# A change to a kernel

A Trainium2 kernel in Tile. Each change is traced through the code before it is run; then its result is given, and at the end why.

## The inputs

From the reference program:

~~~python
D_MODEL = 1024
BATCH = 1
SEQ = 1024
DEPTH = 1
GRID_W = 64
CTX_LEN = 256
LRU_WIDTH = 1280
LRU_BLOCKS = 16
LRU_BLOCK = LRU_WIDTH // LRU_BLOCKS
LRU_CONV = 4
LRU_C = 8.0
RWKV_HEAD = 64
RWKV_WIDTH = 1024
RWKV_HEADS = RWKV_WIDTH // RWKV_HEAD
LORA_W = 64
LORA_A = 64
LORA_G = 160
RWKV_IN = 3 * RWKV_WIDTH + 2 * LORA_W + 2 * LORA_A + LORA_G
N_IN = 2 * LRU_WIDTH + RWKV_IN + 2 * D_MODEL
D_FF = ((8 * D_MODEL // 3 + 255) // 256) * 256
RMS_EPS = 1e-6
GN_EPS = 64e-5
L2_EPS = 1e-12
kernel_name = 'hybrid_rglru_rwkv7_prefix_block'
~~~

The reference program's inputs, by name, type and shape:

~~~text
x: float32 [1, 1024, 1024]
c: float32 [1, 1024]
ctx: float32 [1, 256, 1024]
c_ctx: float32 [1024]
norm_mix_g: float32 [1, 1024]
norm_ffn_g: float32 [1, 1024]
w_mod: float32 [1, 1024, 6144]
b_mod: float32 [1, 6144]
w_in: float32 [1, 1024, 8096]
lru_conv_w: float32 [1, 2, 4, 1280]
lru_conv_b: float32 [1, 2, 1280]
lru_wa: float32 [1, 2, 16, 80, 80]
lru_ba: float32 [1, 2, 1280]
lru_wx: float32 [1, 2, 16, 80, 80]
lru_bx: float32 [1, 2, 1280]
lru_lambda: float32 [1, 2, 1280]
w_o_lru: float32 [1, 1280, 1024]
rwkv_mu: float32 [1, 2, 3488]
rwkv_w0: float32 [1, 2, 1024]
rwkv_w2: float32 [1, 2, 64, 1024]
rwkv_a0: float32 [1, 2, 1024]
rwkv_a2: float32 [1, 2, 64, 1024]
rwkv_g2: float32 [1, 160, 1024]
rwkv_k_k: float32 [1, 1024]
rwkv_k_a: float32 [1, 1024]
rwkv_r_k: float32 [1, 16, 64]
rwkv_ln_g: float32 [1, 1024]
rwkv_ln_b: float32 [1, 1024]
w_o_rwkv: float32 [1, 1024, 1024]
w_out: float32 [1, 1024, 1024]
w_ffn_in: float32 [1, 1024, 5632]
w_ffn_out: float32 [1, 2816, 1024]
norm_final_g: float32 [1024]
~~~

## The kernel

This version passes the check below. Parts that the changes do not touch are left out, as marked.

~~~python
import math
from contextlib import ExitStack
import concourse.bass as bass
import concourse.tile as tile
from concourse import mybir
from concourse._compat import with_exitstack
F32 = mybir.dt.float32
F32R = mybir.dt.float32r
AF = mybir.ActivationFunctionType
ALU = mybir.AluOpType
AX = mybir.AxisListType
PSUM = bass.MemoryType.PSUM
DRAM = bass.MemoryType.DRAM
P = 128
D = 1024
KD = D // P
SEQ = 1024
CTX = 256
T = SEQ + CTX
GRID_W = 64
ROWS = SEQ // GRID_W
LRU = 1280
LBLK = 16
LB = 80
NH = 16
NU = 2 * NH
NSTEP = T // 32
DFF = 2816
KF = DFF // P
# ... lines 30 to 32 left out
RMS_EPS = 1e-6
GN_EPS = 64e-5
L2_EPS = 1e-12
LAT = ((0, 512), (512, 512))
CTXS = ((SEQ, CTX),)
SEGS = LAT + CTXS
UX0, UY0, R0, K0, V0, WD0, AD0, GD0, GL0, GR0 = 0, 10, 20, 28, 36, 44, 45, 46, 47, 55
NOSYNC = mybir.DependencyInfo(mybir.DependencyClass.NoSync, mybir.DependencyReason.DATA)
class Ctx:
    act_last = None
    nheld = 0
    def act(self, *a, **b):
        ins = self.nc.scalar.activation(*a, **b).ins
        if self.act_last is not None:
            self.tc.add_manual_dep(ins, self.act_last, NOSYNC, reason="table order")
        self.act_last = ins.name
def bcast(ap, axis, n):
    a = ap.unsqueeze(axis)
    shape = list(a.shape)
    shape[axis] = n
    return a.to_broadcast(shape)
def split(nc, hi, lo, src, eng=None):
    nc.scalar.copy(hi, src)
    (eng or nc.vector).tensor_tensor(lo, src, hi.bitcast(F32), ALU.subtract)
def split2(nc, hi, lo, src, eng=None):
    nc.vector.tensor_copy(hi, src)
    (eng or nc.vector).tensor_tensor(lo, src, hi.bitcast(F32), ALU.subtract)
def load_split(k, src, n, tag, eng=None):
    nc = k.nc
    raw = k.wpool.tile([P, n], F32, name="wraw_" + tag, tag="wraw", bufs=k.wbufs[0])
    k.wlast = nc.sync.dma_start(raw, src).ins.name
    hi = k.wpool.tile([P, n], F32R, name="whi_" + tag, tag="whi", bufs=k.wbufs[1])
    lo = k.wpool.tile([P, n], F32R, name="wlo_" + tag, tag="wlo", bufs=k.wbufs[1])
    split(nc, hi, lo, raw, eng)
    return hi, lo
def mm3(nc, out, wh, wl, xh, xl, first, last):
    nc.tensor.matmul(out, wh, xh, start=first, stop=False)
    nc.tensor.matmul(out, wh, xl, start=False, stop=False)
    nc.tensor.matmul(out, wl, xh, start=False, stop=last)
def rstd_all(k, pool, psum, src, n, tag, bufs=2):
    nc = k.nc
    sq = pool.tile([P, KD, n], F32, name="sq_" + tag, tag="sq", bufs=bufs)
# ... lines 75 to 77 left out
    ss = psum.tile([P, 512], F32, name="ss_" + tag, tag="ss", bufs=k.ssbufs)
    nc.tensor.matmul(ss[:, 0:n], k.ones, sq[:, 0], start=True, stop=True)
    rt = pool.tile([P, n], F32, name="rt_" + tag, tag="rt", bufs=2)
    nc.scalar.activation(rt, ss[:, 0:n], AF.Sqrt, bias=k.eps_rms, scale=1.0 / D)
    rs = pool.tile([P, n], F32, name="rs_" + tag, tag="rstd", bufs=5)
    nc.vector.reciprocal(rs, rt)
    return rs
def modulated(k, pool, src, rs, n, gs, sh, hi, lo, tag, aside=()):
    nc = k.nc
    for kk in range(KD):
        t = pool(kk) if callable(pool) else pool.tile([P, n], F32, name=f"mt_{tag}_{kk}", tag="mt", bufs=4)
        if kk in aside:
            nc.scalar.activation(t, src[:, kk], AF.Identity, scale=gs[:, kk:kk + 1])
            nc.gpsimd.tensor_tensor(t, t, rs, ALU.mult)
        else:
            nc.vector.scalar_tensor_tensor(t, src[:, kk], gs[:, kk:kk + 1], rs, ALU.mult, ALU.mult)
        nc.scalar.activation(hi[:, kk], t, AF.Identity, bias=sh[:, kk:kk + 1])
        nc.vector.scalar_tensor_tensor(lo[:, kk], t, sh[:, kk:kk + 1], hi[:, kk].bitcast(F32), ALU.add, ALU.subtract)
def in_order(k, dma):
    if k.dma_last is not None:
        k.tc.add_manual_dep(dma.ins, k.dma_last, NOSYNC, reason="order")
    k.dma_last = dma.ins.name
def adaln_pe(k, pool, psum, t, cs):
    nc = k.nc
    wm = pool.tile([P, 2, D], F32, name=f"wm{t}", tag="wm", bufs=2)
    in_order(k, nc.sync.dma_start(wm, k.A["w_mod"][t:t + 2].rearrange("t p f -> p t f")))
    ps = psum.tile([P, 2, 2], F32, name=f"psmod{t}", tag="psmod", bufs=2)
    for i in range(2):
        for kk in range(KD):
            nc.tensor.matmul(ps[:, i], wm[:, i, kk * P:(kk + 1) * P], k.csil[:, kk], start=(kk == 0), stop=(kk == KD - 1))
    nc.vector.tensor_tensor(k.modv[:, t:t + 2], ps, bcast(k.bmod[:, t:t + 2], 2, 2), ALU.add)
def adaln_dve(k, pool, csb, t, cs, n=2):
    nc = k.nc
    wm = pool.tile([P, n, D], F32, name=f"wmt{t}", tag="wmt", bufs=2 if n > 1 else 1)
    in_order(k, nc.sync.dma_start(wm, k.A["w_modT"][t - 8:t - 8 + n].rearrange("t p f -> p t f")))
    for i in range(n):
        for c in cs:
            scr = wm[:, i]
            if c < len(cs) - 1:
                scr = pool.tile([P, D], F32, name=f"scr{t}_{i}_{c}", tag="scr", bufs=1)
            nc.vector.scalar_tensor_tensor(scr, wm[:, i], 1.0, csb[:, c], ALU.mult, ALU.mult, accum_out=k.modv[:, t + i, c:c + 1])
    for c in cs:
        nc.vector.tensor_tensor(k.modv[:, t:t + n, c], k.modv[:, t:t + n, c], k.bmod[:, t:t + n], ALU.add)
def silu_rows(k, pool, n):
    csb = pool.tile([P, n, D], F32, name="csb")
    k.nc.sync.dma_start(csb, bcast(k.A["c_rows"][0:n], 0, P))
    k.nc.scalar.activation(csb, csb, AF.Silu)
    return csb
def small(k, name, shape, pool=None):
    t = (pool or k.cpool).tile(shape, F32, name="c_" + name)
    k.nc.sync.dma_start(t, k.A[name])
    return t
def phase0(k):
# ... lines 131 to 137 left out
    k.ones = k.cpool.tile([P, P], F32, name="ones")
    nc.gpsimd.memset(k.ones, 1.0)
    k.eps_rms = k.cpool.tile([P, 1], F32, name="eps_rms")
    nc.gpsimd.memset(k.eps_rms, RMS_EPS)
    k.eps_gn = k.cpool.tile([P, 1], F32, name="eps_gn")
    nc.gpsimd.memset(k.eps_gn, GN_EPS)
    k.csil = k.cpool.tile([P, KD, 2], F32, name="csil")
    nc.scalar.activation(k.csil, cc, AF.Silu)
    k.modv = k.cpool.tile([P, 48, 2], F32, name="modv")
ASIDE = (3, 6)
P0ORDER = "x0 w0 x1 w1 w2 w3 x2 x3 x4".split()
def phase0_h(k):
    nc, A = k.nc, k.A
    with k.tc.tile_pool(name="p0", bufs=1) as pool, k.tc.tile_pool(name="ps0", bufs=1, space=PSUM) as ps:
# ... lines 152 to 154 left out
        for what in P0ORDER:
# ... lines 156 to 159 left out
            else:
                xs[s] = pool.tile([P, KD, 256], F32, name=f"xt{s}")
                in_order(k, nc.sync.dma_start(xs[s], A["ctxT"] if s == 4 else A["xT"][:, :, s * 256:(s + 1) * 256]))
                rs[s] = rstd_all(k, pool, ps, xs[s], 256, f"x{s}", 1)
        gs = k.cpool.tile([P, 2, KD], F32, name="gs_mix")
        sh = k.cpool.tile([P, 2, KD], F32, name="sh_mix")
# ... lines 166 to 171 left out
def inproj(k, m, ps, segs, mt=P, src=None):
    nc = k.nc
    src = k.A["w_in"][m] if src is None else src
    outs = [(ps.tile([P, 512], F32, name=f"pin{m}_{c}", tag="in", bufs=k.inbufs)[0:mt, 0:w], c, w) for c, w in segs]
    for f in range(2):
        n = KD // 2 * mt
        raw = k.wpool.tile([P, n], F32, name=f"wraw{m}_{f}", tag="wraw", bufs=2)
        nc.sync.dma_start(raw, src[:, f * n:(f + 1) * n])
        hi = k.wpool.tile([P, n], F32R, name=f"whi{m}_{f}", tag="whi", bufs=2)
        lo = k.wpool.tile([P, n], F32R, name=f"wlo{m}_{f}", tag="wlo", bufs=2)
# ... lines 182 to 193 left out
def phase_ux(k):
    nc = k.nc
    k.inbufs = 3
    with k.tc.tile_pool(name="pux", bufs=1) as pool, k.tc.tile_pool(name="psux", bufs=2, space=PSUM) as ps, \
            k.tc.tile_pool(name="pl1", bufs=1) as k.lpool1, k.tc.tile_pool(name="plru", bufs=4) as lp:
# ... lines 199 to 203 left out
        for m in range(10):
            outs = inproj(k, UX0 + m, k.psin, SEGS)
            u = pool.tile([P, T], F32, name=f"ux{m}", tag="ux")
            ul = u[:, 0:SEQ].rearrange("p (r c) -> p r c", c=GRID_W)
            for q in range(2):
                nc.scalar.copy(ul[:, :, 32 * q:32 * q + 32], outs[q][0].rearrange("p (c r) -> p r c", r=ROWS))
            nc.scalar.copy(u[:, SEQ:T], outs[2][0])
            nc.sync.dma_start(k.ux_d[m * P:(m + 1) * P, :], u)
            while done < LYIELD * (m * P // (2 * LT)) - 4:
# ... lines 213 to 216 left out
        for q in range(n):
# ... lines 218 to 221 left out
            for j in range(KD * q // n, KD * (q + 1) // n):
                outs = inproj(k, V0 + j, k.psin, SEGS)
                with k.tc.high_priority(offset=1500):
                    zv = pool.tile([P, T], F32, name=f"zv{j}", tag="ux")
                    shift(k, zv, held(k, outs, VEV), V0 + j - R0)
                v_rows(k, pool, ps, zv, j)
        for _ in bg:
# ... lines 229 to 231 left out
NFILL = 15
VEV = 2
INLO = 1
POFF = 400
def plain(k, start=0):
    jobs = [(UY0 + i, k.uy_d, i) for i in range(10)]
    jobs += [(GL0 + i, k.gl_d, i) for i in range(8)] + [(GR0 + i, k.gr_d, i) for i in range(8)]
    for m, dst, i in jobs[start:]:
        for o, c, w in inproj(k, m, k.psin, LAT):
            u = k.evp.tile([P, 512], F32, name=f"ev{m}_{c}", tag="ev", bufs=EVB)
            k.nc.scalar.copy(u, o)
            k.nc.sync.dma_start(dst[i * P:(i + 1) * P, c:c + w], u)
        yield
def prio_next(k, g, off):
    with k.tc.high_priority(offset=off):
        next(g, None)
def lru_consts(k):
# ... lines 249 to 256 left out
    w = k.lpool0.tile([LT, 5] + n[1:], F32, name="lt", tag="lt", bufs=1)
# ... lines 258 to 270 left out
    k.cpos = k.lpool1.tile(n, F32, name="cpos")
    nc.vector.scalar_tensor_tensor(k.cpos, p, 2.0, ab, ALU.mult, ALU.add)
    nc.vector.tensor_scalar(k.cpos, k.cpos, 8.0, None, ALU.mult)
    k.cneg = k.lpool1.tile(n, F32, name="cneg")
    nc.vector.tensor_scalar(k.cneg, k.cpos, -1.0, None, ALU.mult)
LT = 120
NT = 11
LQ = (CTXS[0], LAT[0], LAT[1])
LORD = ((0, 1, 2), (0, 2, 1))
LYIELD = 24
LRB = dict(lup=5, lxc=4, lg0=5, lg1=4, la=10, lh=4, ll=4, lst=4, gw=3, gwr=1, lho=1)
def lru_tiles(k, pool, ps):
    nc, act = k.nc, k.act
    def tile_(nm, tag, shape=(LT, 512), dt=F32):
        return pool.tile(list(shape), dt, name=nm, tag=tag, bufs=LRB[tag])
    rows = lambda t: min(LT, LRU - t * LT)
    def weights(t, d):
        gw = tile_(f"gw{t}_{d}", "gw", (LT, 3, 2 * LT), F32R)
        r = slice(0, rows(t))
        raw = tile_(f"gwr{t}_{d}", "gwr", (LT, 2, 2 * LT))
        nc.sync.dma_start(raw, k.A["lru_w"][t, d])
        nc.scalar.copy(gw[r, 0], raw[r, 0])
        nc.vector.tensor_tensor(gw[r, 1], raw[r, 0], gw[r, 0].bitcast(F32), ALU.subtract)
        if rows(t) == LT:
            nc.scalar.activation(gw[:, 2], raw[:, 1], AF.Identity, scale=k.lsel[:, 0:1])
            nc.vector.scalar_tensor_tensor(gw[:, 2], raw[:, 1], k.lsel[:, 1:2], gw[:, 2].bitcast(F32), ALU.mult, ALU.add)
        return gw
    def conv(p, d, q):
# ... lines 299 to 301 left out
        for t in ts(p):
# ... lines 303 to 314 left out
            for j in range(3):
                nc.vector.scalar_tensor_tensor(xc, tap(j), k.lcw[r, t, d, j:j + 1], xc, ALU.mult, ALU.add)
            out.append(xc)
        return out
    def gates(p, d, q, xcs, gws):
        w = LQ[q][1]
        hl = []
        for t, xc in zip(ts(p), xcs):
# ... lines 323 to 325 left out
            nc.vector.tensor_tensor(lo, xc, hi.bitcast(F32), ALU.subtract)
            hl.append((hi, lo))
        out = []
        for i, t in enumerate(ts(p)):
# ... lines 330 to 332 left out
            if rows(t) == LT:
                st = tile_(f"lst{t}_{d}_{q}", "lst", dt=F32R)[:, 0:w]
                c = slice(0, 40) if i == 0 else slice(80, LT)
                for x, y in enumerate((0, 1, 0)):
                    nc.sync.dma_start(st[40 * x:40 * x + 40].bitcast(F32), hl[1 - i][y][c].bitcast(F32))
                passes.append((2, st))
            pg = ps.tile([LT, 2, 512], F32, name=f"pg{t}_{d}_{q}", tag="pg", bufs=2)
            for g in range(2):
                for x, (v, m) in enumerate(passes):
                    nc.tensor.matmul(pg[r, g, 0:w], gw[r, v, g * LT:g * LT + rows(t)], m, start=(x == 0), stop=(x == len(passes) - 1))
            z = []
            for g, b in enumerate((k.lba, k.lbx)):
                y = tile_(f"lg{g}{t}_{d}_{q}", f"lg{g}")[r, 0:w]
                act(y, pg[r, g, 0:w], AF.Sigmoid, bias=b[r, t, d:d + 1])
                z.append(y)
            out.append([xcs[i]] + z)
        return out
    def rates(p, d, q, cur):
        w = LQ[q][1]
        for i, t in enumerate(ts(p)):
            r = slice(0, rows(t))
            xc, z, gi = cur[i]
            a = tile_(f"la{t}_{d}_{q}", "la")[r, 0:w]
            nc.gpsimd.tensor_tensor(gi, gi, xc, ALU.mult)
            act(a, z, AF.Exp, scale=k.cneg[r, t, d:d + 1])
            nc.gpsimd.tensor_tensor(xc, a, a, ALU.mult)
            act(z, z, AF.Tanh, scale=k.cpos[r, t, d:d + 1])
            nc.vector.scalar_tensor_tensor(z, xc, 1.0, z, ALU.add, ALU.mult)
            cur[i] = (a, z, gi)
    last, held_h, ho = {}, {}, {}
    def finish(p, d, q, cur):
        for a, s, gi in cur:
            act(s, s, AF.Sqrt)
        for i, t in enumerate(ts(p)):
            a, s, gi = cur[i]
            r, w = slice(0, rows(t)), LQ[q][1]
# ... lines 369 to 385 left out
    gws = None
    for n, u in enumerate(units):
        p, d, q = u
        if q == 0:
# ... lines 390 to 402 left out
KBB = 2
INDVE = 1
# ... lines 405 to 417 left out
def held(k, outs, n):
    out = []
    for i, (p, c, w) in enumerate(outs):
        if i < n:
            t = k.evp.tile([P, 512], F32, name=f"held{k.nheld}", tag="ev", bufs=EVB)[:, 0:w]
            k.nheld += 1
            k.nc.scalar.copy(t, p)
            p = t
        out.append((p, c, w))
    return out
def mu_consts(k):
    nc = k.nc
    k.mu = small(k, "mu", [P, 27, 2], k.hpool)
    k.mu2 = small(k, "mu2", [LORA_G2, 2], k.hpool)
    for n, mu, sh in (("cmu", k.mu, [P, 27]), ("cmu2", k.mu2, [LORA_G2, 1])):
        c = k.hpool.tile(sh, F32, name=n)
        flat = mu if len(mu.shape) == 3 else bcast(mu, 1, 1)
        nc.vector.tensor_reduce(c, flat, AX.X, ALU.add)
        nc.vector.tensor_scalar(c, c, -1.0, 1.0, ALU.mult, ALU.add)
        setattr(k, n, c)
def a2_consts(k):
    nc = k.nc
    k.blk2 = small(k, "blk2", [P, 2], k.c2pool)
    k.rkblk = small(k, "rkblk", [P, KD, 2], k.c2pool)
    k.kk_k = small(k, "rwkv_k_k", [P, KD], k.c2pool)
    k.ka = small(k, "rwkv_k_a", [P, KD], k.c2pool)
    k.ka1 = k.c2pool.tile([P, KD], F32, name="ka1")
    nc.vector.tensor_scalar(k.ka1, k.ka, -1.0, 1.0, ALU.mult, ALU.add)
    k.w0 = small(k, "rwkv_w0", [P, 2, KD], k.c2pool)
    k.a0 = small(k, "rwkv_a0", [P, 2, KD], k.c2pool)
def kk_norm(k, pool, ps, zk, u, parts):
    nc = k.nc
    ss = ps.tile([P, 8, 2], F32, name=f"kss{u}", tag="aux")
    for o, n, j in parts:
        sq = k.prep.tile([P, 512], F32, name=f"ksq{u}_{o}", tag="ksq", bufs=2)
        nc.scalar.activation(sq[:, 0:n], zk[:, o:o + n], AF.Square, scale=k.kk_k[:, j:j + 1])
        for t in range(n // P):
            nc.tensor.matmul(ss[:, o // P + t], sq[:, t * P:(t + 1) * P], k.blk2, start=True, stop=True)
    rt = k.prep.tile([P, 8, 2], F32, name=f"krt{u}", tag="krt", bufs=1)
    nc.scalar.activation(rt, ss, AF.Sqrt)
    nc.vector.tensor_scalar(rt, rt, L2_EPS, None, ALU.max)
    rr = k.prep.tile([P, 8, 2], F32, name=f"krr{u}", tag="krr", bufs=1)
    nc.vector.reciprocal(rr, rt)
    kk = pool.tile([P, SEQ], F32, name=f"kk{u}", tag="kk", bufs=2)
    for o, n, j in parts:
        rx = k.prep.tile([P, 4, 2, 64], F32, name=f"krx{u}_{o}", tag="ksq", bufs=2)
        nc.scalar.copy(rx[:, 0:n // P], bcast(rr[:, o // P:o // P + n // P], 3, 64))
        pb = ps.tile([P, 512], F32, name=f"kpb{u}_{o}", tag="aux")
        for t in range(n // P):
            nc.tensor.transpose(pb[:, t * P:(t + 1) * P], rx[:, t].rearrange("p a b -> p (a b)"), k.ident)
        nc.vector.scalar_tensor_tensor(kk[:, o:o + n], zk[:, o:o + n], k.kk_k[:, j:j + 1], pb[:, 0:n], ALU.mult, ALU.mult)
    return kk
def v_rows(k, pool, ps, zv, j):
    nc = k.nc
    for o, n in SEGS:
        nt = n // P
        vt = pool.tile([P, 4, P], F32, name=f"vt{j}_{o}", tag="vt")
        pv = ps.tile([P, 4, P], F32, name=f"pv{j}_{o}", tag="aux", bufs=1)
        for t in range(nt):
            nc.tensor.transpose(pv[:, t], zv[:, o + t * P:o + (t + 1) * P], k.ident)
        nc.scalar.copy(vt[:, 0:nt], pv[:, 0:nt])
        nc.sync.dma_start(k.v_d.rearrange("(t p) c -> p t c", p=P)[:, o // P:o // P + nt, j * P:(j + 1) * P], vt[:, 0:nt])
def step_of(d, c):
    lat = SEQ // 32
    c = c + 8 if c < lat else c - lat
    return c if d == 0 else (7 - c if c < 8 else 47 - c)
def steps(ap, d, c, n, by=1, base=0):
    a = step_of(d, c) - base
    return ap[a::(by if d == 0 else -by)][0:n]
def wkv_operands(k, pool, ps, u, zr, zk, kk, ws, bc):
    nc = k.nc
    n = 256
    def place(i):
        return (4 * u + i, SEQ) if u < 2 else (u - 2, i * n)
    def gates(i):
# ... lines 493 to 496 left out
        for d in range(2):
            G = k.gpad[d][k.gturn % 2]
            lo_, hi_ = (0, 64) if d == 0 else (1, 65)
            pz = ps.tile([P, 2, n], F32, name=f"pz{j}_{o}_{d}", tag="pz", bufs=1)
            for g in range(2):
                for w in (wh, wl):
                    nc.tensor.matmul(pz[:, g], w[:, g, d], k.lora[g][d][:, sl], start=(w is wh), stop=(w is wl))
            k.act(G[:, :, lo_:hi_], pz[:, 0].rearrange("p (a b) -> p a b", b=64), AF.Sigmoid, bias=k.w0[:, d, j:j + 1])
            a = pool.tile([P, n], F32, name=f"av{j}_{o}_{d}", tag="av", bufs=4)
# ... lines 506 to 509 left out
            else:
                nc.vector.tensor_tensor_scan(f, k.reset[:, 0:260], f, 0.0, ALU.mult, ALU.add)
            Gs.append(G)
            as_.append(a)
        k.gturn += 1
        return Gs, as_
    def operands(i, Gs, as_):
# ... lines 517 to 521 left out
        tl = lambda nm, d, b=4: pool.tile([P, n], F32, name=f"{nm}{j}_{o}_{d}", tag=nm, bufs=b)
        kds, kms = [], []
        def store(t, dst, d):
            for c in range(2):
                u0 = d * NH + 2 * j
                nc.sync.dma_start(steps(dst, d, o // 32 + c, 4, 2, base)[:, :, u0:u0 + 2].rearrange("e r h i -> r e (h i)"),
                                  t[64 * c:64 * c + 64])
        for d in range(2):
# ... lines 530 to 533 left out
            em = pool.tile([P, 4, 65], F32, name=f"em{j}_{o}_{d}", tag="em", bufs=4)
# ... lines 535 to 538 left out
            (nc.gpsimd if 0 in POOLOPS else nc.vector).tensor_tensor(kd, kd, zk[:, sl], ALU.mult)
            kds.append(kd)
            kb = pool.tile([P, 4, 2, 2, 32], F32, name=f"kb{j}_{o}_{d}", tag="kb", bufs=KBB)
            kr = pool.tile([P, 4, 2, 2, 32], F32, name=f"kr{j}_{o}_{d}", tag="kr", bufs=3)
            c16 = lambda t: t.rearrange("p (a b) -> p a b", b=32)
            o16 = lambda t, x: t[:, :, :, x].rearrange("p e c s -> p (e c) s")
            (nc.gpsimd if 2 in POOLOPS else nc.vector).tensor_tensor(o16(kb, 0), c16(kd), c16(ep), ALU.mult)
            nc.vector.scalar_tensor_tensor(a, kk[:, sl], -1.0, a, ALU.mult, ALU.mult)
            (nc.gpsimd if 1 in POOLOPS else nc.vector).tensor_tensor(o16(kb, 1), c16(a), c16(ep), ALU.mult)
            s3 = lambda t: t.rearrange("p (e c s) -> p e c s", c=2, s=32)
            e3 = lambda w: em[:, :, w].rearrange("p e (c s) -> p e c s", s=32)
            nc.gpsimd.tensor_tensor(kr[:, :, :, 1], s3(kk[:, sl]), e3(inc), ALU.mult)
            if lat:
                nc.gpsimd.tensor_tensor(kr[:, :, :, 0], s3(zr[:, sl]), e3(ex), ALU.mult)
            else:
                nc.gpsimd.memset(kr[:, :, :, 0], 0.0)
            for h in range(2):
                nc.sync.dma_start(steps(k.skb_d[not lat][:, 0:64], d, o // 32, 8, 1, base)[:, :, d * NH + 2 * j + h].rearrange("s p f -> p s f"),
                                  kr[64 * h:64 * h + 64].rearrange("p e c x s -> p (e c) (x s)"))
            kt = pool.tile([P, 4, P], F32, name=f"kt{j}_{o}_{d}", tag="kt", bufs=2)
            pt = ps.tile([P, 4, P], F32, name=f"pkt{j}_{o}_{d}", tag="aux")
            for e in range(4):
                nc.tensor.transpose(pt[:, e], kb[:, e].rearrange("p c x s -> p (c x s)"), k.ident)
            nc.scalar.copy(kt, pt)
            store(kt, k.ska_d[not lat], d)
            kms.append((kb, kr))
        pm = ps.tile([P, 2, 2, 4, 64], F32, name=f"pm{j}_{o}", tag="pm", bufs=1)
        for d, (kb, kr) in enumerate(kms):
            for e in range(4):
                for c in range(2):
                    for h in range(2):
                        r = slice(64 * h, 64 * h + 64)
                        nc.tensor.matmul(pm[64 * c:64 * c + 64, h, d, e], kb[r, e, c].rearrange("p x s -> p (x s)"),
                                         kr[r, e, c].rearrange("p x s -> p (x s)"), start=True, stop=True)
            for c in range(2):
                g = slice(64 * d + 32 * c, 64 * d + 32 * c + 32)
                nc.scalar.copy(bc[g, :, 4 * i:4 * i + 4].rearrange("s t e h -> s h e t"), pm[64 * c + 32:64 * c + 64, :, d, :, 32:64])
            km = pool.tile([P, 4, 2, 64], F32, name=f"km{j}_{o}_{d}", tag="km", bufs=2)
            nc.vector.tensor_tensor(km, pm[:, :, d].rearrange("p h e i -> p e h i"), bcast(bcast(k.msk[:, d], 1, 2), 1, 4), ALU.mult)
            store(km.rearrange("p e h i -> p e (h i)"), k.skb_d[not lat][:, 64:P], d)
        if lat:
            nc.gpsimd.tensor_tensor(kds[0], kds[0], kds[1], ALU.add)
            nc.gpsimd.tensor_tensor(kds[0], kds[0], zr[:, sl], ALU.mult)
            pbn = ps.tile([P, 2, 2], F32, name=f"pbn{j}_{o}", tag="aux")
            for t in range(2):
                nc.tensor.matmul(pbn[:, t], kds[0][:, t * P:(t + 1) * P], k.rkblk[:, j], start=True, stop=True)
            nc.vector.tensor_copy(k.bonus[:, o // P:o // P + 2, j], pbn)
    for grp in ((0, 1), (2, 3)):
# ... lines 587 to 590 left out
def wkv_inverse(k, pool, bcs):
    nc = k.nc
    n, u0 = len(bcs), bcs[0][0]
    bpt = pool.tile([P, n, 32, 32], F32, name=f"bp{u0}", tag="bp", bufs=BPB)
    for i, (u, bc) in enumerate(bcs):
        nc.vector.transpose(bpt[0:64, i], bc[0:64])
        nc.vector.transpose(bpt[64:P, i, :, ::-1], bc[64:P, ::-1, :])
    X = pool.tile([P, n, 32, 32], F32, name=f"X{u0}", tag="X", bufs=XB)
    nc.gpsimd.memset(X, 0.0)
    nc.gpsimd.memset(X.rearrange("p n a b -> p n (a b)")[:, :, ::33], 1.0)
    yield
    for t in range(31):
        m = 31 - t
        tmp = pool.tile([P, 512], F32, name=f"it{u0}_{t}", tag="itmp", bufs=1)
# ... lines 605 to 610 left out
    xos = pool.tile([P, n, 32, 32], F32, name=f"xo{u0}", tag="bp", bufs=BPB)
    for i, (u, _) in enumerate(bcs):
        ctx = u < 2
        xo = xos[:, i]
# ... lines 615 to 628 left out
def gate(k, pool, pin, ps):
    nc = k.nc
    sub = lambda out, a, b: nc.vector.tensor_tensor(out, a, b.bitcast(F32), ALU.subtract)
    z, z2 = [k.zrp.tile([mt, SEQ], F32, name=f"gd{mt}", tag="zr", bufs=2) for mt in (P, LORA_G2)]
    shift(k, z, held(k, inproj(k, GD0, pin, LAT), GEV), GD0 - R0)
    k.act(z, z, AF.Sigmoid)
    zh, zl = [[pool.tile([P, 512], F32R, name=f"gz{t}{i}", tag=t, bufs=2) for i in range(2)] for t in ("km", "kt")]
# ... lines 636 to 639 left out
    zs = pool.tile([P, SEQ], F32R, name="gzs", tag="bc", bufs=2)
# ... lines 641 to 645 left out
    raw = pool.tile([P, D], F32, name="g2raw", tag="zk", bufs=2)
    nc.sync.dma_start(raw, k.A["rwkv_g2"][0:P])
    gl2, gx2 = [pool.tile([P, 2, 512], F32R, name="g2" + n, tag="kk", bufs=2) for n in "ls"]
    gs = []
    for i in range(2):
        c = slice(i * 512, i * 512 + 512)
        gh, gl, gx = pool.tile([P, 512], F32R, name=f"g2h{i}", tag="kb", bufs=KBB), gl2[:, i], gx2[:, i]
        split2(nc, gh, gl, raw[:, c])
        r2 = k.prep.tile([LORA_G2, 512], F32, name=f"g2r{i}", tag="ksq", bufs=2)
# ... lines 655 to 657 left out
        for x in (1, 3):
            sub(gx[q[x]], r2, gx[q[0]])
        gs.append((gh, gl, gx))
    for t in range(8):
        s = slice(t * P, (t + 1) * P)
        for c, (gh, gl, gx) in enumerate(gs):
            pg = (ps.tile([P, 512], F32, name=f"pgate{t}_{c}", tag="aux") if GAUX else pin.tile([P, 512], F32, name=f"pgate{t}_{c}", tag="in", bufs=k.inbufs))
            for i, (x, g) in enumerate(((zh[t // 4], gh), (zh[t // 4], gl), (zl[t // 4], gh), (zs, gx))):
                nc.tensor.matmul(pg, x[:, s if x is zs else slice(t % 4 * P, t % 4 * P + P)], g, start=(i == 0), stop=(i == 3))
            for h, tag in enumerate(("ep", "em")):
                e = pool.tile([P, 260], F32, name=f"gate{t}_{c}_{h}", tag=tag, bufs=4)[:, 0:256]
                nc.scalar.copy(e, pg[:, h * 256:h * 256 + 256])
                nc.sync.dma_start(k.gate_d[s, c * 512 + h * 256:][:, 0:256], e)
def lora_inputs(k, cp, pool, pin):
    nc = k.nc
    k.lora = []
    for g, m in enumerate((WD0, AD0)):
        outs = inproj(k, m, pin, SEGS)
        x = [cp.tile([P, T], F32R, name=f"lora{g}_{d}") for d in range(2)]
        for o, n, t, w, zp in ((0, SEQ, "zr", SEQ, k.zrp), (SEQ, CTX, "ksq", 512, k.prep)):
            z = zp.tile([P, w], F32, name=f"lz{g}_{o}", tag=t, bufs=2)[:, 0:n]
# ... lines 679 to 682 left out
            for d in range(2):
                a, b = [slice(64 * i, 64 * i + 64) for i in (d, 1 - d)]
                nc.vector.tensor_copy(x[d][a, c], z[a])
                nc.vector.tensor_tensor(x[d][b, c], z[a], x[d][a, c].bitcast(F32), ALU.subtract)
        k.lora.append(x)
def phase_a2(k, hc):
    nc, A, tc = k.nc, k.A, k.tc
    k.inbufs = 3
    NUNIT = 2 + KD
    with tc.tile_pool(name="pprep", bufs=1) as k.prep, tc.tile_pool(name="pzr", bufs=1) as k.zrp, tc.tile_pool(name="pa2c", bufs=1) as cp, \
            tc.tile_pool(name="pa2", bufs=2) as pool, tc.tile_pool(name="psa2", bufs=2, space=PSUM) as ps, \
# ... lines 694 to 697 left out
        k.pdec = cp.tile([P, 2, 20, KD], F32, name="pdec")
        k.reset = cp.tile([P, 261], F32, name="reset")
# ... lines 700 to 702 left out
        for d in range(2):
            g = [cp.tile([P, 4, 65], F32, name=f"gpad{d}_{i}") for i in range(2)]
            for t in g:
                nc.gpsimd.memset(t[:, :, (64 if d == 0 else 0):][:, :, 0:1], 0.0)
            k.gpad.append(g)
        k.msk = cp.tile([P, 2, 64], F32, name="msk")
        nc.sync.dma_start(k.msk, A["wkv_mask"])
        lora_inputs(k, cp, pool, pin)
        gate(k, pool, pin, ps)
        invs, ws, held_bc = [], {}, []
        def turn(n):
            with tc.high_priority(offset=INVP if k.unit >= INVU else 0):
                for _ in range(n):
                    while invs and next(invs[0], 0) == 0:
                        invs.pop(0)
        def weights(j):
            if j not in ws:
                raw = k.wpool.tile([P, 512], F32, name=f"lwr{j}_{len(ws)}", tag="wraw", bufs=2)
                nc.sync.dma_start(raw, A["lora_w"][j])
                w = [pool.tile([P, 2, 2, P], F32R, name=f"lw{x}{j}", tag="lw" + x, bufs=2) for x in "hl"]
                split2(nc, *[t.rearrange("p g d c -> p (g d c)") for t in w], raw)
                ws.clear()
                ws[j] = w
            return ws[j]
        def prepare(u):
            zk = pool.tile([P, SEQ], F32, name=f"zk{u}", tag="zk", bufs=2)
            if u < 2:
                parts = [(i * CTX, CTX, 4 * u + i) for i in range(4)]
                for o, _, j in parts:
                    shift(k, zk, held(k, inproj(k, K0 + j, pin, CTXS), CEV), K0 + j - R0, SEQ - o)
                return None, zk, kk_norm(k, pool, ps, zk, u, parts)
            j = u - 2
            shift(k, zk, held(k, inproj(k, K0 + j, pin, LAT), KEV), K0 + j - R0)
            zr = k.zrp.tile([P, SEQ], F32, name=f"zr{u}", tag="zr", bufs=2)
            shift(k, zr, held(k, inproj(k, R0 + j, pin, LAT), REV), j)
            return zr, zk, kk_norm(k, pool, ps, zk, u, [(o, n, j) for o, n in LAT])
        fill = plain(k, NFILL)
        nd = FILLA
        for _ in range(FILLA):
            next(fill)
        def due(x):
            for (a, b), (c, d) in zip(FPTS, FPTS[1:]):
                if x <= c:
                    return (b + (d - b) * (x - a) / (c - a)) * (26 - NFILL)
            return 26 - NFILL
        nxt = prepare(0)
        for u in range(NUNIT):
            cur, k.unit = nxt, u
            bc = pool.tile([P, 32, 16, 2], F32, name=f"bc{u}", tag="bc", bufs=2)
            for i, _ in enumerate(wkv_operands(k, pool, ps, u, *cur, weights, bc)):
                if i == 0 and u + 1 < NUNIT:
                    nxt = prepare(u + 1)
                    if u == 0:
                        hc.close()
                        ip = right.enter_context(tc.tile_pool(name="pinv", bufs=1, side="right"))
                turn(1 if u + 1 < NUNIT else LASTN)
                while nd < due(4 * u + i + 1):
                    next(fill, None)
                    nd += 1
            held_bc.append((u, bc.rearrange("p t a b -> p t (a b)")))
            if any(u == r[-1] for r in ROUNDS):
                turn(100)
                invs.append(wkv_inverse(k, ip, held_bc))
                held_bc = []
                turn(1)
# ... lines 768 to 772 left out
INVO = 0
LQ0 = ()
BPB = 1
XB = 1
INVP = 0
INVU = 9
FILLA = 0
ROUNDS = ((0, 1), (2, 3), (4, 5), (6, 7), (8,), (9,))
FPTS = ((0, 0), (38, 1), (40, 1))
NEND = 3
SETV = 0
PACE = 1
MORE = (1, 2, 3)
NRD = 3
XPACE = 1
GNI = 1
GAUX = 1
EVB = 2
NRING = 3
ORDER = ([8, 9] + list(range(8)), [9, 8] + list(range(7, -1, -1)))
def wkv_setup(k):
    nc, bp = k.nc, k.bp
    z = lambda n, sh: bp.tile(sh, F32, name=n)
    k.ska = [z(f"ska{i}", [P, NU, 64]) for i in range(NRING)]
    k.skb = [z(f"skb{i}", [P, NU, 64]) for i in range(NRING)]
    for i, t in enumerate(k.ska):
        nc.scalar.copy(t[0:64], bcast(k.ident[0:64, 0:64], 1, NU))
    k.tvu = [[z(f"tvu{a}_{i}", [P, 2, 8, 64]) for i in range(3)] for a in range(2)]
    k.pb = z("pb", [P, 2, 20, KD])
# ... lines 802 to 806 left out
def chunk(s, d):
    return ORDER[d][s // 4], (s % 4 if d == 0 else 3 - s % 4)
def pair(ap, i0, i1):
    return ap[i0:i1 + 1:i1 - i0] if i1 > i0 else ap[i0::i1 - i0][0:2]
def chunk_id(s, d):
    b, c = chunk(s, d)
    return 4 * b + c
def new_tvu(k, s, a):
    nc = k.nc
    src = pair(k.v_d.rearrange("(c s) f -> c s f", s=32), chunk_id(s, 0), chunk_id(s, 1))
    t = k.tvu[a][s % 3]
    nc.sync.dma_start(t[64:96].rearrange("p d h i -> p d (h i)"), src[:, :, a * 512:a * 512 + 512].rearrange("d s f -> s d f"))
    return t
def wkv_load(k, s):
    nc = k.nc
    ska, skb = k.ska[s % NRING], k.skb[s % NRING]
    if s % 4 == 0:
        xc = k.bpool.tile([P, 4, 2, 4, 32], F32, name=f"xc{s}", tag="xc", bufs=2)
        nc.sync.dma_start(xc.rearrange("p n a v t -> p (n a v t)"), (k.x_d[:, s - 8:s - 4] if s >= 8 else k.xc_d[:, s:s + 4]).rearrange("p s f -> p (s f)"))
        k.xc[s // 4] = xc
    lat, c = s >= 8, s - 8 if s >= 8 else s
    for t, src in ((skb, k.skb_d), (ska[64:P], k.ska_d)):
        nc.sync.dma_start(t.rearrange("p u f -> p (u f)"), src[not lat][c].rearrange("r u f -> r (u f)"))
def wkv_chain(k, a):
    nc, pool, ps = k.nc, k.bpool, k.psb
    def mm(*a, **b):
        k.pe_last = nc.tensor.matmul(*a, **b, start=True, stop=True).ins.name
    def copy(out, src):
        (nc.vector.tensor_copy if k.turn % 5 in COPYD else nc.scalar.copy)(out, src)
        k.turn += 1
    unit = lambda d, i: d * NH + a * 8 + i
    units = [(v, g, slice(32 * g, 32 * g + 32), g // 2, (g % 2) * 4 + v) for v in range(4) for g in range(4)]
    def outputs(s, tvu):
        if s < 8:
            return
        skb = k.skb[s % NRING]
        py = k.psb2.tile([P, 4, 64], F32, name=f"py{s}_{a}", tag="py", bufs=1)
        for v, g, gr, d, i in units:
            mm(py[gr, v], skb[:, unit(d, i), 0:32], tvu[:, d, i])
        ys = k.op.tile([P, 256], F32, name=f"ys{s}_{a}", tag="ys", bufs=4)
        copy(ys, py.rearrange("p v i -> p (v i)"))
        for d in range(2):
            nc.sync.dma_start(k.y_d[d, chunk_id(s, d), 2 * a:2 * a + 2].rearrange("h t f -> (h t) f"), ys[64 * d:64 * d + 64])
# ... lines 850 to 852 left out
    for s in range(NSTEP):
# ... lines 854 to 859 left out
        t = ps.tile([P, 2, 4, 64], F32, name=f"ru{s}_{a}", tag="ru", bufs=2)
# ... lines 861 to 863 left out
        r = pool.tile([P, 4, 64], F32, name=f"rs{s}_{a}", tag="rs", bufs=2)
        copy(r, t[:, 0])
        yield
        if a == 0:
# ... lines 868 to 873 left out
        for g in range(4):
            copy(tvu[96:P, g // 2, g % 2 * 4:g % 2 * 4 + 4], t[32 * g:32 * g + 32, 1])
        yield
        if nxt is not None:
            pn = (k.psb2 if a and s >= 8 else ps).tile([P, 8, 64], F32, name=f"pn{s}_{a}", tag="pn", bufs=1)
# ... lines 879 to 881 left out
            for d in range(2):
                h = slice(64 * d, 64 * d + 64)
                nt = nxt[0:64, d]
                if s % 2 == 0:
                    copy(nt, pn[h])
                else:
                    b1, c1 = chunk(s + 1, d)
                    pv = k.pb[h, :, b1 * 2 + c1 // 2, a * 4:a * 4 + 4].rearrange("p h j -> p j h")
                    nc.vector.tensor_tensor(nt.rearrange("p (j h) i -> p j h i", h=2), pn[h].rearrange("p (j h) i -> p j h i", h=2), bcast(pv, 3, 64), ALU.mult)
        yield
        if a == 1:
# ... lines 893 to 897 left out
def lru_out(k, pool, ps):
    nc, A = k.nc, k.A
    for q in range(2):
        sl = slice(q * 512, q * 512 + 512)
        hs = []
        for i in range(10):
            r = slice(i * P, (i + 1) * P)
            h = pool.tile([P, 512], F32, name=f"lh{q}_{i}", tag="lh", bufs=2)
            u = pool.tile([P, 512], F32, name=f"lu{q}_{i}", tag="lu", bufs=2)
# ... lines 907 to 911 left out
            hi = pool.tile([P, 512], F32R, name=f"lhi{q}_{i}", tag="lhi", bufs=10)
            lo = pool.tile([P, 512], F32R, name=f"llo{q}_{i}", tag="llo", bufs=10)
            split(nc, hi, lo, h, nc.vector if on_dve else nc.gpsimd)
            hs.append((hi, lo))
        for o in range(KD):
            raw = pool.tile([P, 10 * P], F32, name=f"olr{q}_{o}", tag="olr", bufs=1)
            nc.sync.dma_start(raw, A["w_o_lru"][o])
            whi = pool.tile([P, 10 * P], F32R, name=f"olh{q}_{o}", tag="olh", bufs=2)
            wlo = pool.tile([P, 10 * P], F32R, name=f"oll{q}_{o}", tag="oll", bufs=2)
            for c in (slice(0, 5 * P), slice(5 * P, 10 * P)):
                split(nc, whi[:, c], wlo[:, c], raw[:, c], nc.gpsimd)
            g = pool.tile([P, 512], F32, name=f"olg{q}_{o}", tag="olg", bufs=2)
            nc.sync.dma_start(g, k.gl_d[o * P:(o + 1) * P, sl])
            k.act(g, g, AF.Sigmoid)
            p = ps.tile([P, 512], F32, name=f"pol{q}_{o}", tag="fl", bufs=2)
            for i in range(10):
                c = slice(i * P, (i + 1) * P)
                hi, lo = hs[i]
                for x, (w, h) in enumerate(((whi, hi), (whi, lo), (wlo, hi))):
                    ins = nc.tensor.matmul(p, w[:, c], h, start=(i + x == 0), stop=(i == 9 and x == 2)).ins
                    if k.pe_after is not None:
                        k.tc.add_manual_dep(ins, k.pe_after, NOSYNC, reason="pace")
# ... lines 934 to 938 left out
LASTN = 2
CTXP = 8
CTXO = 1500
SETO = 1000
TAIL = 45
FILLAT = (3, 7)
COPYD = (1, 3)
CTXW = 1
KEV = 0
REV = 0
CEV = 0
GEV = 2
LEV = 2
GNY = 1
GNS = (28, 32, 36)
NFEND = 40
POOLOPS = (0, 1)
def phase_b(k):
    tc = k.tc
    k.gnp = k.root.enter_context(tc.tile_pool(name="gnp", bufs=1, side="right"))
    with tc.tile_pool(name="bp", bufs=1) as k.bp, tc.tile_pool(name="olp", bufs=1) as op, \
            tc.tile_pool(name="psc1", bufs=1, space=PSUM) as k.psb, tc.tile_pool(name="psc2", bufs=1, space=PSUM) as k.psb2, \
            tc.tile_pool(name="pso", bufs=1, space=PSUM) as pso:
# ... lines 962 to 966 left out
        for _ in range(FILL0):
# ... lines 968 to 997 left out
        for _ in back:
# ... lines 999 to 1004 left out
def adaln_rest(k):
    nc, A = k.nc, k.A
    csb = k.gnp.tile([P, D], F32, name="csb1", tag="rows", bufs=2)
    nc.sync.dma_start(csb, bcast(A["c_rows"][0], 0, P))
    nc.scalar.activation(csb, csb, AF.Silu)
    for t in range(16, 48):
        wm = k.gnp.tile([P, D], F32, name=f"wmr{t}", tag="big", bufs=GBUFS)
        ins = nc.sync.dma_start(wm, A["w_modT"][t - 8]).ins
        pace(k, ins)
        nc.vector.scalar_tensor_tensor(wm, wm, 1.0, csb, ALU.mult, ALU.mult, accum_out=k.modv[:, t, 0:1])
        nc.vector.tensor_tensor(k.modv[:, t, 0:1], k.modv[:, t, 0:1], k.bmod[:, t:t + 1], ALU.add)
        yield
HALVES = ((2, 3, 4, 5), (0, 1, 6, 7))
HSEGS = (((256, 0, 512),), ((0, 0, 256), (768, 256, 256)))
def half_load(k, half, dst, src, paced=False):
    for t, c, w in HSEGS[half]:
        ins = k.nc.sync.dma_start(dst[..., c:c + w], src[..., t:t + w]).ins
        if paced:
            pace(k, ins)
def pace(k, ins):
    k.tc.add_manual_dep(ins, k.wlast, NOSYNC, reason="pace")
def norms(k, pool, ps):
    k.lng, k.lnb = [pool.tile([P, D], F32, name="c_" + n, tag="rows", bufs=2) for n in ("lng", "lnb")]
    k.nc.sync.dma_start(k.lng, k.A["rwkv_ln_g"])
    k.nc.sync.dma_start(k.lnb, k.A["rwkv_ln_b"])
    for tb, last in ((3, GNS[0] - 1), (4, GNS[0] - 1), (2, GNS[1] - 1), (5, GNS[1] - 1), (1, 35), (6, 35)):
        while k.step < last:
            yield
        yield from group_norm(k, pool, ps, tb)
GBUFS = 7
def group_norm(k, pool, ps, tb, out=None):
# ... lines 1036 to 1039 left out
    big = lambda nm: pool.tile([P, NH, 64], F32, name=f"{nm}{tb}", tag="big", bufs=GBUFS)
    sm = lambda nm: pool.tile([P, NH], F32, name=f"{nm}{tb}", tag=nm, bufs=1)
    flat = lambda t: t.rearrange("p a i -> p (a i)")
    y, v, g = big("gy"), big("gv"), big("gg")
    y1 = k.c1p.tile([P, NH, 64], F32, name="gy1_7") if tb == 7 else big("gy1")
# ... lines 1045 to 1051 left out
        for _ in range(GNY):
# ... lines 1053 to 1081 left out
    for q in range(2):
# ... lines 1083 to 1087 left out
        pt = ps.tile([P, 4, P], F32, name=f"prw{tb}_{q}", tag="gn", bufs=k.gnbufs)
# ... lines 1089 to 1095 left out
def proj(k, ps, name, w, nk, xs, n=512):
    nc = k.nc
    p = ps.tile([P, 512], F32, name=name, tag="mm", bufs=5)
    for kk in range(nk):
        c = slice(kk * P, (kk + 1) * P)
        mm3(nc, p[:, 0:n], w[0][:, c], w[1][:, c], xs[0](kk), xs[1](kk), kk == 0, kk == nk - 1)
    return p
def pieces(k, nm, tag, bufs):
    pool = k.hap if tag == "ha" else k.xp
    return [pool.tile([P, KD, 512], F32R, name=nm + x, tag=tag, bufs=bufs) for x in ("hi", "lo")]
def rwkv_weight(k, half, o):
    return load_split(k, k.A["w_o_rwkv"][o], D, f"or{half}_{o}", k.nc.gpsimd)
def rwkv_out(k, half, rhl, mhl, back, ready):
    nc, pool = k.nc, k.c1p
    for o in range(KD):
        w = ready.pop(0) if ready else rwkv_weight(k, half, o)
        rows = slice(o * P, (o + 1) * P)
        g = pool.tile([P, 512], F32, name=f"gr{half}_{o}", tag="gg", bufs=2)
        t = pool.tile([P, 512], F32, name=f"gt{half}_{o}", tag="gt", bufs=2)
# ... lines 1115 to 1122 left out
def mix_out(k, half, mhl, back):
    for o in range(KD):
        w = load_split(k, k.A["w_out"][o], D, f"wo{half}_{o}", k.nc.gpsimd)
        p = proj(k, k.ps, f"pwo{half}_{o}", w, KD, (lambda i: mhl[0][:, i], lambda i: mhl[1][:, i]))
        x = k.x1[:, o, half * 512:half * 512 + 512]
        k.nc.vector.scalar_tensor_tensor(x, p, k.modv[:, 16 + o, 0:1], x, ALU.mult, ALU.add)
        back(o)
def phase_c1(k):
    nc, A, tc = k.nc, k.A, k.tc
    r0 = pieces(k, "r0", "ha", 2)
    k.x1 = k.xp.tile([P, KD, SEQ], F32, name="x1")
    r1 = pieces(k, "r1", "hb", 4)
    gens = [group_norm(k, k.gnp, k.ps2, tb, r1) for tb in (0, 7)]
    def advance(n):
        for _ in range(n):
            while gens and next(gens[0], 0) == 0:
                gens.pop(0)
    with tc.tile_pool(name="c1p", bufs=1) as k.c1p:
# ... lines 1141 to 1149 left out
        def first(o):
            advance(8 + GNY)
            if o == 2:
                for x in range(2):
                    nc.sync.dma_start(r1[x][:, :, P:3 * P].bitcast(F32), k.rw_d[1, x, :, :, P:3 * P])
        def more(n, half):
            def go(o):
                if o % 2 == 1:
                    half_load(k, half, k.x1[:, o - 1:o + 1, half * 512:half * 512 + 512], A["xT"][:, o - 1:o + 1], XPACE)
                for _ in range(n):
                    next(mod, None)
            return go
# ... lines 1162 to 1167 left out
    k.gs = nrm.tile([P, KD], F32, name="gs_ffn")
    nc.vector.tensor_scalar(k.gs, k.modv[:, 32:40, 0], 1.0, None, ALU.add)
    nc.vector.tensor_tensor(k.gs, k.gs, k.gffn, ALU.mult)
    k.sh = nrm.tile([P, KD], F32, name="sh_ffn")
# ... lines 1172 to 1175 left out
def modt(k, box, kk, tag):
    if kk % 4 == 0:
        box[0] = k.gnp.tile([P, 4, 256], F32, name=f"mt_{tag}_{kk}", tag="big", bufs=GBUFS)
    return box[0][:, kk % 4]
def rstd_x1(k, sl, tag):
    nc = k.nc
    ss = k.ps2.tile([P, 512], F32, name="ss_" + tag, tag="ss", bufs=2)
    for q in range(2):
        sq = k.gnp.tile([P, 4, 256], F32, name=f"sq_{tag}_{q}", tag="big", bufs=GBUFS)
        nc.scalar.activation(sq, k.x1[:, 4 * q:4 * q + 4, sl], AF.Square)
        for i in range(4):
            nc.tensor.matmul(ss[:, 0:256], k.ones, sq[:, i], start=(q + i == 0), stop=(q == 1 and i == 3))
    return rstd(k, ss[:, 0:256], tag)
def rstd(k, ss, tag):
    rt = k.gnp.tile([P, 256], F32, name="rt_" + tag, tag="rt", bufs=1)
    k.nc.scalar.activation(rt, ss, AF.Sqrt, bias=k.eps_rms, scale=1.0 / D)
    rs = k.gnp.tile([P, 256], F32, name="rs_" + tag, tag="rstd", bufs=2)
    k.nc.vector.reciprocal(rs, rt)
    return rs
def ffn_norm(k, half):
    h = pieces(k, f"h{half}", "hb", 4)
    for s in range(2):
        sl, ho = slice(half * 512 + s * 256, half * 512 + s * 256 + 256), slice(s * 256, s * 256 + 256)
        rs = rstd_x1(k, sl, f"f{half}_{s}")
        mt = lambda kk, box=[None]: modt(k, box, kk, f"f{half}_{s}")
        modulated(k, mt, k.x1[:, :, sl], rs, 256, k.gs, k.sh, h[0][:, :, ho], h[1][:, :, ho], f"f{half}_{s}")
    return h
NQ = 2
OUTQ = 2
OUTP = ()
LASTC = ((0, 256), (256, 256), (512, 256), (768, 256))
FIRST = [(i, q) for q in range(2) for i in range(NQ)] + [(i, q) for i in range(NQ, 4) for q in range(2)]
FGROUPS = ((0, 4), (4, 4), (8, 4), (12, 4), (16, 3), (19, 3))
def phase_c2(k):
    nc, A, tc = k.nc, k.A, k.tc
    with tc.tile_pool(name="pc2f", bufs=2) as pool:
        def up(f, i, ws, q, ah, al):
            xs = (lambda j: k.h[q][0][:, j], lambda j: k.h[q][1][:, j])
            pg, pu = [proj(k, k.ps, f"pf{n}{f}_{q}", w, KD, xs) for n, w in zip("gu", ws)]
            a = pool.tile([P, 512], F32, name=f"sil{f}_{q}", tag="sil")
            nc.scalar.activation(a, pg, AF.Silu)
            nc.vector.tensor_tensor(a, a, pu, ALU.mult)
            split(nc, ah[:, 2 * i + q], al[:, 2 * i + q], a)
        def down(o, c, n, w, nf, ah, al, f0):
            q, b = c // 512, slice(c % 512, c % 512 + n)
            p = proj(k, k.ps, f"pfo{f0}_{o}_{c}", w, nf, (lambda j: ah[:, 2 * j + q, b], lambda j: al[:, 2 * j + q, b]), n)
            x = k.x1[:, o, c:c + n]
            nc.vector.scalar_tensor_tensor(x, p[:, 0:n], k.modv[:, 40 + o, 0:1], x, ALU.mult, ALU.add)
        win = lambda f, x: [load_split(k, A["w_ffn_in"][t], D, f"fi{t}" + x) for t in (f, KF + f)]
        for f0, nf in FGROUPS:
# ... lines 1226 to 1239 left out
            else:
                wh, wl = pieces(k, "fol", "hb", 4)
                for o in range(KD):
                    raw = k.wpool.tile([P, nf * P], F32, name=f"wraw_l{o}", tag="wraw", bufs=k.wbufs[0])
                    nc.sync.dma_start(raw, A["w_ffn_out"][o][:, f0 * P:])
                    split(nc, wh[:, o, 0:nf * P], wl[:, o, 0:nf * P], raw)
                for c, n in LASTC:
                    ss = k.ps2.tile([P, 512], F32, name=f"ss_o{c}", tag="ss", bufs=2)
                    for o in range(KD):
                        down(o, c, n, (wh[:, o], wl[:, o]), nf, ah, al, f0)
                        x = k.x1[:, o, c:c + n]
                        sq = k.gnp.tile([P, 512], F32, name=f"sq_o{c}_{o}", tag="big", bufs=GBUFS)
# ... lines 1252 to 1255 left out
def phase_out(k, c0, n, ss):
    nc = k.nc
    for c in range(c0, c0 + n, 256):
        rs = rstd(k, ss[:, c - c0:c - c0 + 256], f"o{c}")
        t0 = (256, 512, 0, 768)[c // 256]
        for q in range(OUTQ):
            m = KD // OUTQ
            xn = k.gnp.tile([P, 4, 256], F32, name=f"xo{c}_{q}", tag="big", bufs=GBUFS)[:, 0:m]
            (nc.gpsimd if q in OUTP else nc.vector).tensor_tensor(xn, k.x1[:, m * q:m * q + m, c:c + 256], bcast(rs, 1, m), ALU.mult)
            nc.sync.dma_start(k.out.rearrange("(k p) t -> p k t", p=P)[:, m * q:m * q + m, t0:t0 + 256], xn)
def scratch(k):
    d = k.dpool
    t = lambda n, s: d.tile(s, F32, name=n)
# ... lines 1269 to 1284 left out
def tile_hybrid_block(ctx: ExitStack, tc: tile.TileContext, A, out, stop=None, dump=None):
    k = Ctx()
    k.tc, k.nc, k.A, k.out = tc, tc.nc, A, out
    pool = lambda *a, **b: ctx.enter_context(tc.tile_pool(*a, **b))
# ... lines 1289 to 1291 left out
    def end(name, **arrs):
        if dump is not None and stop == name:
            for n, a in ((n, arrs[n]) for n in dump):
                k.nc.sync.dma_start(dump[n], a)
        return stop == name
    k.ssbufs = 2
    phase0(k)
    with ExitStack() as ha, ExitStack() as hc:
        k.hpool = hp = ha.enter_context(tc.tile_pool(name="hpool", bufs=1))
        cp = hc.enter_context(tc.tile_pool(name="hcp", bufs=1, side="right"))
        k.h = [[p.tile([P, KD, n], F32R, name=f"h{n}{x}") for x in ("hi", "lo")] for p, n in ((hp, SEQ), (cp, CTX))]
        k.wpool = ha.enter_context(tc.tile_pool(name="wpool", bufs=2))
        k.psin = ha.enter_context(tc.tile_pool(name="psin", bufs=1, space=PSUM))
# ... lines 1305 to 1307 left out
        k.evp = ha.enter_context(tc.tile_pool(name="evp", bufs=1))
# ... lines 1309 to 1311 left out
        k.bonus = k.cpool.tile([P, 8, 8, 2], F32, name="bonus")
# ... lines 1313 to 1324 left out
    k.ps = pool(name="psc", bufs=1, space=PSUM)
# ... lines 1326 to 1331 left out
def unlayout(r):
    import numpy as np
    return np.ascontiguousarray(np.asarray(r).T.reshape(GRID_W, ROWS, D).transpose(1, 0, 2).reshape(1, SEQ, D))
# ... lines 1335 to 1339 left out
    def ktiles(a):
        return ca(a.reshape(-1, P, a.shape[1]).transpose(1, 0, 2))
    def wtiles(w):
        kin, n = w.shape
        return ca(w.reshape(kin // P, P, n // P, P).transpose(2, 1, 0, 3).reshape(n // P, P, kin))
    def cols(v):
        return ca(v.reshape(-1, P).T)
# ... lines 1347 to 1361 left out
    def ltile(v):
        v = np.pad(v, [(0, 0)] * (v.ndim - 1) + [(0, NT * LT - LRU)]).reshape(v.shape[:-1] + (NT, LT))
        return ca(np.moveaxis(v, (-1, -2, 0), (0, 1, 2)))
# ... lines 1365 to 1417 left out
_INS = ['x', 'c', 'ctx', 'c_ctx', 'norm_mix_g', 'norm_ffn_g', 'w_mod', 'b_mod', 'w_in', 'lru_conv_w', 'lru_conv_b',
# ... lines 1419 to 1421 left out
def kernel(**inputs):
# ... lines 1423 to 1429 left out
    for name, a in layout({n: inputs[n] for n in _INS}).items():
        a = _np.ascontiguousarray(a)
        arrays[f"in_{name}_dram"] = a
        args[name] = nc.dram_tensor(f"in_{name}_dram", a.shape, _mybir.dt.from_np(a.dtype), kind="ExternalInput").ap()
    out = nc.dram_tensor("out_0_dram", (D, SEQ), F32, kind="ExternalOutput").ap()
# ... lines 1435 to 1439 left out
~~~

## The check

Each version is built for the chip and then run in the instruction-level simulator with its race detector on. The run must end, and the outputs must be finite and agree with the reference within bounds. A version can fail by a data race, a semaphore race, a deadlock, NaN or inf, wrong values, a read of memory that it has not written, or a refusal by the build. The simulator fills memory that was never written with NaN and refuses most reads of bytes that still belong to an earlier tile. Tile gives a tile its slot at its first write; tiles of one tag take their slots in the order in which the code first writes them, while other ready work may be reordered; a deadlock over slots is found when the kernel is built.

## Change 1, to the kernel above

~~~diff
--- before.py
+++ after.py
@@ -520,7 +520,7 @@
         s0 = o // 64
         sl = slice(i * n, i * n + n)
         tl = lambda nm, d, b=4: pool.tile([P, n], F32, name=f"{nm}{j}_{o}_{d}", tag=nm, bufs=b)
-        kds, kms = [], []
+        kds = []
         def store(t, dst, d):
             for c in range(2):
                 u0 = d * NH + 2 * j
@@ -561,9 +561,8 @@
                 nc.tensor.transpose(pt[:, e], kb[:, e].rearrange("p c x s -> p (c x s)"), k.ident)
             nc.scalar.copy(kt, pt)
             store(kt, k.ska_d[not lat], d)
-            kms.append((kb, kr))
-        pm = ps.tile([P, 2, 2, 4, 64], F32, name=f"pm{j}_{o}", tag="pm", bufs=1)
-        for d, (kb, kr) in enumerate(kms):
+            if d == 0:
+                pm = ps.tile([P, 2, 2, 4, 64], F32, name=f"pm{j}_{o}", tag="pm", bufs=1)
             for e in range(4):
                 for c in range(2):
                     for h in range(2):
~~~

### Trace

1. Hunk 1 drops the list `kms`; `kds` stays. Hunk 2 drops `kms.append((kb, kr))`, creates `pm` (tag "pm", `bufs=1`, PSUM) only when `d == 0`, and removes the second `for d` header. The matmuls, the copies into `bc`, the `km` multiply and its store keep their indentation, so they join the body of the first `for d in range(2)`. Tags involved: kb, kr, pm, km, kt, aux, bc. DRAM involved: `skb_d`, `ska_d`.

2. Does any surviving line still need `kms`? In the printed part its only uses were the append and the `enumerate`, both gone. Lines 517 to 521, 530 to 533 and 535 to 538 are partly left out, but they come before the append and are not touched. `kds` is still appended once per d and read as `kds[0]`, `kds[1]` after the loop. Names resolve.

3. Do the joined lines rebind something the d=1 trip needs? They bind `e`, `c`, `h`, `r`, `g`, `km`. `e` and `h` were already loop names in this body. `store` has its own `c`. `c16`, `o16`, `s3` and `e3` take arguments or read `em`, `ex`, `inc`; printed lines rebind none of these in the joined part. `j`, `o`, `i`, `sl`, `base`, `lat` are untouched. Whether a left-out line reads an outer `r`, `g` or `c` cannot be seen; no printed line in the d body does.

4. Is `pm` bound on both trips? At d=0 the `if` creates it; at d=1 the same object is used. Its shape `[P, 2, 2, 4, 64]` is 1024 fp32, 4 KiB per partition: two banks, dim h choosing the bank, and d choosing columns 0-255 or 256-511 inside it. One `pm` per `operands` call, as before, so tag order and slot count do not move.

5. Order by hand. Before: kb0, kr0, pkt0, kb1, kr1, pkt1, pm mm d=0, bc/km d=0, pm mm d=1, bc/km d=1. Now: kb0, kr0, pkt0, pm mm d=0, bc/km d=0, kb1, kr1, pkt1, pm mm d=1, bc/km d=1. Operands: `kb` halves 0 and 1 are written by `o16(kb, 0)` and `o16(kb, 1)`, `kr` halves by the gpsimd multiply and the multiply or `memset`, all earlier in the same trip. Every byte the d=0 matmuls read is written first.

6. Could the d=1 matmuls, `start=True`, damage the d=0 results in the same bank? The Trainium skill's PSUM page states that first_mm clears only bits over bank × quadrant, not data. Every matmul here is a one-shot with `start=True, stop=True`, so no later addition relies on a cleared bit. The d=0 data is also consumed by the scalar copies and the vector multiply.

7. Does a PSUM collision arise between TensorE at d=1 and the scalar or vector reads at d=0? They share both banks. They touch one tile, `pm`, and Tile orders same-bank pairs of two engines within a tensor. That ordering covers the copy against the `km` multiply also.

8. Row tiles: h=0 contracts partitions 0-63 into bank 0, h=1 contracts 64-127 into bank 1. Two row tiles therefore never meet in one bank. The pkt1 transposes now sit on the PE between the two matmul groups, but write an "aux" tile, which is a different bank from live `pm`.

9. Slots. kb has `KBB=2`, kr 3, kt 2, km 2, em and av 4. The last reader of `kb`/`kr` at d=0 moves earlier, ahead of kb1. First-write order inside each tag is unchanged: kb0, kb1; km0, km1; kt0, kt1; aux pkt0, pkt1, pbn. A circular wait would need some d=0 reader to depend on a d=1 write. The bc copy reads only `pm`; `km` reads `pm` and `k.msk`; the stores read only `km`. The previous call's `pm` is freed by readers that precede this call. No cycle closes.

10. Destinations. `bc[g]` with g = 64d+32c covers partitions 0, 32, 64, 96 once each over d and c. `store` to `skb_d[...][:, 64:P]` fills rows 64-127, while the kr DMA fills rows 0-63, and units `d * NH + 2 * j` separate the d trips. Nothing overlaps after reordering.

11. After the loop, `kds[0]` is rewritten by gpsimd and read by the bonus matmuls; `kds[0]` was read for `kb` in trip 0. That order is unchanged. The `k.act` chain is not entered by the moved lines, which use `nc.scalar.copy`.

12. Weighing: no fault found. The riskiest new access is the d=1 matmul group into banks just read for d=0, closed by `pm` being one tile with disjoint d columns and one-shot matmuls. The remaining risk is a left-out line that reads `r`, `g` or `c`. The forecast is that the version passes.

Verdict before the run: it passes the check (chance of passing: 94 in 100).

### Result

The version passed the check. It also gave the right result on a Trainium2 chip.

## Why change 1 passed

A near version failed with a data race:

~~~text
PsumBankConflict: PSUM bank conflict (core 0): PE WRITE(pm0_1024_0_7061) and the earlier PE WRITE(pm0_1024_0_7061) both use PSUM bank 6, partitions 0-31, and nothing orders them: the earlier instruction is PE instruction #3141 and engine PE is only synchronized with PE instructions through #3117. PSUM collision: two Tensor Engine matmuls from different row tiles (stationary operands at SBUF partitions 0 and 64, tiling mode 64x64) write the same PSUM bank quadrant (partitions 0-63 and 0-63) without ordering. The PE array runs different row tiles of one tiling mode concurrently; on trn2 this is NRT error 1004 (PSUM_COLLISION) at 4 or more fp32 columns per matmul and silently wrong sums at 1-2  [cut]
~~~

From that version to this one:

~~~diff
--- before.py
+++ after.py
@@ -521,5 +521,5 @@
         sl = slice(i * n, i * n + n)
         tl = lambda nm, d, b=4: pool.tile([P, n], F32, name=f"{nm}{j}_{o}_{d}", tag=nm, bufs=b)
-        kds, kms = [], []
+        kds = []
         def store(t, dst, d):
             for c in range(2):
@@ -562,18 +562,17 @@
             nc.scalar.copy(kt, pt)
             store(kt, k.ska_d[not lat], d)
-            kms.append((kb, kr))
-        for d, (kb, kr) in enumerate(kms):
-            pm = ps.tile([P, 2, 4, 64], F32, name=f"pm{j}_{o}_{d}", tag="pm", bufs=2)
+            if d == 0:
+                pm = ps.tile([P, 2, 2, 4, 64], F32, name=f"pm{j}_{o}", tag="pm", bufs=1)
             for e in range(4):
                 for c in range(2):
                     for h in range(2):
                         r = slice(64 * h, 64 * h + 64)
-                        nc.tensor.matmul(pm[64 * c:64 * c + 64, h, e], kb[r, e, c].rearrange("p x s -> p (x s)"),
+                        nc.tensor.matmul(pm[64 * c:64 * c + 64, h, d, e], kb[r, e, c].rearrange("p x s -> p (x s)"),
                                          kr[r, e, c].rearrange("p x s -> p (x s)"), start=True, stop=True)
             for c in range(2):
                 g = slice(64 * d + 32 * c, 64 * d + 32 * c + 32)
-                nc.scalar.copy(bc[g, :, 4 * i:4 * i + 4].rearrange("s t e h -> s h e t"), pm[64 * c + 32:64 * c + 64, :, :, 32:64])
+                nc.scalar.copy(bc[g, :, 4 * i:4 * i + 4].rearrange("s t e h -> s h e t"), pm[64 * c + 32:64 * c + 64, :, d, :, 32:64])
             km = pool.tile([P, 4, 2, 64], F32, name=f"km{j}_{o}_{d}", tag="km", bufs=2)
-            nc.vector.tensor_tensor(km, pm.rearrange("p h e i -> p e h i"), bcast(bcast(k.msk[:, d], 1, 2), 1, 4), ALU.mult)
+            nc.vector.tensor_tensor(km, pm[:, :, d].rearrange("p h e i -> p e h i"), bcast(bcast(k.msk[:, d], 1, 2), 1, 4), ALU.mult)
             store(km.rearrange("p e h i -> p e (h i)"), k.skb_d[not lat][:, 64:P], d)
         if lat:
~~~

The easiest place to break is the pair of matmul groups for `h` = 0 and 1. `r = slice(64 * h, 64 * h + 64)` puts their stationary operands at partitions 0 and 64, two row tiles, which the array may run concurrently. By the skill's PSUM page, different row tiles must not write one bank at the same time.

The line that holds is `pm = ps.tile([P, 2, 2, 4, 64], ...)` indexed `pm[..., h, d, e]`. One `h` spans 2 × 4 × 64 = 512 fp32, exactly 2 KiB, so `h` selects the bank and `d` only the column half. Opposite row tiles stay in separate banks even when the d=1 matmuls run.

The near version used `[P, 2, 4, 64]` per `d`, 512 fp32 in all. Both `h` fell in one bank, and its message names stationary partitions 0 and 64 writing the same quadrants of bank 6 unordered. Tile gives two TensorE writes queue order only, which is not enough across row tiles.

Within this version, d=1 matmuls against d=0 reads are ordered by Tile as same-bank accesses to one tile, and `start=True` clears bits, not data.

The trace in hindsight. The forecast was right. Step 12 is wrong to call the d=1 matmul group a new access: the order before the change, as step 5 lists it, already puts that group after the d=0 reads of the same `pm`. The other steps hold. Step 8 decided it: `h` = 0 and `h` = 1 never share a bank, which rests on the count in step 4, 1024 fp32 over two banks with `h` choosing. Step 12 ranks the d=1 writes after d=0 reads as riskiest, though the near version's run shows the row-tile split of step 8 was the narrow point.

Step 3 left open whether a left-out line reads an outer `r`, `g` or `c`; the pass settles that for the outputs checked. The slot order of step 9 is settled too, since the build found no deadlock.

To carry over. When a change moves or reshapes a PSUM tile written by matmuls of one tiling mode whose stationary operands start at partitions 0 and 64 and whose outputs share partition quadrants, count the bytes per row-tile index and check that each row tile keeps its own 2 KiB bank, unless something orders the two.
